# A change to a kernel

A Trainium2 kernel in raw Bass. Each change is traced through the code before it is run; then its result is given, and at the end why.

## The inputs

From the reference program:

~~~python
D_MODEL = 2048
BATCH = 1
SEQ = 256
DEPTH = 1
GRID_W = 64
CTX_LEN = 256
MIX_W = D_MODEL
GDN_W = MIX_W // 2
HYENA_W = MIX_W - GDN_W
GDN_HEADS = 8
GDN_HEAD_DIM = GDN_W // GDN_HEADS
GDN_CONV = 5
GDN_CHUNK = 64
HYENA_CONV = 3
HYENA_EMB = 33
HYENA_FILTER_W = 64
HYENA_DECAY_TARGET = 1e-2
HYENA_FAST_PCT = 0.3
HYENA_SLOW_PCT = 1.5
D_FF = ((8 * D_MODEL // 3 + 255) // 256) * 256
EPS = 1e-6
COL_K = 0
COL_V = COL_K + GDN_W
COL_Q = COL_V + GDN_W
COL_BETA = COL_Q + GDN_W
COL_Z = COL_BETA + 4 * GDN_HEADS
COL_HY = COL_Z + GDN_W
IN_COLS = COL_HY + 3 * HYENA_W
kernel_name = "hybrid_gdn_hyena_prefix_dit_block"
~~~

The reference program's inputs, by name, type and shape:

~~~text
x: float32 [1, 256, 2048]
c: float32 [1, 2048]
ctx: float32 [1, 256, 2048]
c_ctx: float32 [2048]
w_mod: float32 [1, 2048, 12288]
b_mod: float32 [1, 12288]
norm_pre_mix: float32 [1, 2048]
norm_post_mix: float32 [1, 2048]
norm_pre_ffn: float32 [1, 2048]
norm_post_ffn: float32 [1, 2048]
w_in: float32 [1, 2048, 7200]
conv_qkv: float32 [1, 5, 3072]
a_log: float32 [1, 2, 8]
dt_bias: float32 [1, 2, 8]
gdn_norm: float32 [1, 128]
conv_hy: float32 [1, 3, 3072]
conv_hy_b: float32 [1, 3072]
filt_w1: float32 [1, 33, 64]
filt_b1: float32 [1, 64]
filt_freq1: float32 [1, 64]
filt_w2: float32 [1, 64, 64]
filt_b2: float32 [1, 64]
filt_freq2: float32 [1, 64]
filt_w3: float32 [1, 64, 64]
filt_b3: float32 [1, 64]
filt_freq3: float32 [1, 64]
filt_w4: float32 [1, 64, 2048]
hyena_bias: float32 [1, 1024]
w_out: float32 [1, 2048, 2048]
w_gate: float32 [1, 2048, 5632]
w_up: float32 [1, 2048, 5632]
w_down: float32 [1, 5632, 2048]
~~~

## The kernel

This version passes the check below. Parts that the changes do not touch are left out, as marked.

~~~python
from contextlib import ExitStack
import numpy as np
import concourse.bass as bass
from concourse import mybir
F32 = mybir.dt.float32
F32R = mybir.dt.float32r
BF16 = mybir.dt.bfloat16
I32 = mybir.dt.int32
ALU = mybir.AluOpType
ACT = mybir.ActivationFunctionType
P = 128
D = 2048
KT_N = D // P
# ... lines 14 to 19 left out
HY_CH = 1024
# ... lines 21 to 25 left out
FW = 64
# ... lines 27 to 29 left out
TILE = 2048
# ... lines 31 to 39 left out
class Stream:
# ... lines 41 to 65 left out
    def at(self, t):
        p = next(p for p in reversed(list(self.phases.values())) if t >= p.base)
        return p, (t - p.base) // p.n, (t - p.base) % p.n
# ... lines 69 to 81 left out
    def landed(self, p, i, j):
        s = p.raw[j]
        before = sum(1 for t in range(p.base) if self.raw[t] == s)
# ... lines 85 to 88 left out
def host_constants():
# ... lines 90 to 95 left out
    c["c_lev"] = np.concatenate([pairs, blocks]).transpose(1, 0, 2).astype(f).copy()
    c["c_sq"] = np.stack([i == j, i <= j, i >= j, np.ones((P, P), bool)]).transpose(1, 0, 2).astype(f).copy()
    t = np.arange(SEQ, dtype=np.float64)[:, None]
    w = 2 * np.pi * (np.arange(SEQ, dtype=np.float64)[None, :] + 0.5) / (2 * SEQ)
    C, S = np.cos(t * w), np.sin(t * w)
    tile = lambda a: a.astype(f).reshape(2, P, SEQ).transpose(1, 0, 2)
    c["c_dft"] = np.stack([tile(C), tile(S), tile(C.T / SEQ), tile(-S.T / SEQ)], axis=1).copy()
# ... lines 103 to 108 left out
    c["c_pos"] = z.T.copy()
    hi, lo = np.log(1e-2) / 0.3, np.log(1e-2) / 1.5
    deltas = np.abs(np.linspace(lo, hi, HY_CH, dtype=f))
    win = np.exp(-t01[:, None] * deltas[None, :]).astype(f)
    c["c_win"] = win.reshape(2, P, HY_CH).transpose(1, 0, 2).copy()
    return c
def build(nc, A, out):
    ctx = ExitStack()
    with ctx:
        base0 = (nc.sbuf_base + 63) // 64 * 64
        KB = 1024
        def at(name, kb, shape, dt=F32):
            return nc.alloc_sbuf_tensor_at(name, shape, dt, offset=base0 + int(kb * KB))
        def sem(name):
            return ctx.enter_context(nc.semaphore(name))
        hh = at("h_hi", 0, [P, KT_N, TOK], F32R)
        hl = at("h_lo", 32, [P, KT_N, TOK], F32R)
        raw = [at(f"w_raw{s}", 64 + 8 * s, [P, TILE]) for s in range(RAW_SLOTS)]
        whi = [at(f"w_hi{s}", 88 + 8 * s, [P, TILE], F32R) for s in range(SPLIT_SLOTS)]
        wlo = [at(f"w_lo{s}", 104 + 8 * s, [P, TILE], F32R) for s in range(SPLIT_SLOTS)]
        whi.append(at("w_hi_extra", 156, [P, TILE], F32R))
        wlo.append(at("w_lo_extra", 132, [P, TILE], F32R))
        lev = at("lev", 120, [P, 13, P], BF16)
        levf = at("lev_f32", 140, [P, 13, P])
# ... lines 133 to 143 left out
        hv = [at(f"head_vectors{u}", kb, [P, 7 * NCHUNK * 2]) for u, kb in enumerate((131, 205.0625))]
# ... lines 145 to 156 left out
        utok = at("u_tok", 148, [P, 2, HY_CH])
# ... lines 158 to 163 left out
        bA, bM, bY, bDT, bD, bBeta = (at(n, G0_ + 1 + 2 * q, [P, NCHUNK, P])
                                      for q, n in enumerate(("A", "M", "YT", "DT", "D", "beta_rows")))
        ex = at("decay_kq", G0_ + 13, [P, 2, P])
        ktok, vtok, kT, qe = ([at(f"{n}{u}", G0_ + 14 + 8 * u + 2 * q, [P, NCHUNK, P]) for u in range(2)]
                              for q, n in enumerate(("k_tok", "v_tok", "k_T", "qe")))
        bZ = [at(f"Z{d}", G0_ + 30 + 2 * d, [P, NCHUNK, P]) for d in range(2)]
        att, bS, vt = ([at(f"{n}{d}", G0_ + 34 + 2 * q + d, [P, 2, P]) for d in range(2)] for q, n in enumerate(("attn", "S", "v_new")))
# ... lines 171 to 174 left out
        ssb = at("sumsq_o", 205.375, [P, 4, 2])
        xc = at("xc", 156, [P, KT_N, TOK])
        xsq = at("x_sq", 188, [P, 4, TOK])
        rr = at("rms", 192, [P, 3, TOK])
# ... lines 179 to 186 stand in the diff
        mtile_o = [at(f"w_mod_tile_o{s}", 188 + 8 * s, [P, TILE]) for s in range(2)]
        macc_d = at("w_mod_sum_d", 22, [P, 512])
        mpiece_d = [at(f"w_mod_piece_d{s}", 24 + 2 * s, [P, 512]) for s in range(4)]
        gb = at("gate_rows", 188, [P, 3, TOK])
        filt = at("filt", 8, [P, 2, 2 * HY_CH])
        dft_f = at("dft_front", 24, [P, 2, 2, SEQ])
        fm = at("filter_mlp", 28, [FW, 4, SEQ])
        hb0 = at("hy_bias", 36, [1, HY_CH])
        fw = at("filter_w", 40, [FW, 3 * FW + 2 * HY_CH])
        ab = at("taps_sum_diff", 48, [P, 2, 2, HY_CH])
        kri_f = [at(f"k_re_im_front{part}", kb, [P, 2, 4, SEQ]) for part, kb in enumerate((132, 148))]
        win = at("window", 80, [P, 2, HY_CH])
        fv = at("filter_v", 207.0625, [FW, 8])
        kri = at("k_re_im", 32, [P, KT_N, TOK])[:, :, SEQ:]
        dft = at("dft", 80, [P, 4, 2, SEQ])
        pp = [[at(f"prod{part}{f}", kb, [P, HY_CH]) for f, kb in enumerate(kbs)]
              for part, kbs in enumerate(((162.0625, 166.0625), (170.0625, 179.0625)))]
# ... lines 204 to 227 left out
        G = [ctx.enter_context(nc.psum_tensor(f"g{i}", [P, 512], F32)) for i in range(6)]
        O = [ctx.enter_context(nc.psum_tensor(f"o{i}", [P, 512], F32)) for i in range(2)]
        GA = Phase("gates", 1, 1, [2], [1])
        H0, Hf = Phase("head0", 3, 1, [0, 1, 0]), Phase("heads_first", 6, 1, [1, 0] * 3, [1, 0] * 3)
# ... lines 232 to 237 left out
        st = Stream([GA, H0, Hf, H, HT, W0, W, Fa0, Fa, Fb, DN])
        st.plan()
        N_CONST = 10
        in_order = lambda a, p, first: (A[a], [first + j for j in range(p.n)], p.n)
        of_heads = lambda h: [7 * (h + 1) + j for j in range(3)] + [7 * h + j for j in range(3, 6)]
        src = {"gates": in_order("w_gates_t", GA, 0), "head0": in_order("w_heads_t", H0, 0),
               "heads_first": (A["w_heads_t"], of_heads(0), 0), "heads": (A["w_heads_t"], of_heads(1) + of_heads(2), 14),
               "heads_tail": (A["w_heads_t"], [7 * HEADS - 4, 7 * HEADS - 3, 7 * HEADS - 2] + [7 * h + 6 for h in range(HEADS)], 0),
# ... lines 246 to 249 left out
        kri_d = nc.dram_tensor("k_re_im_spilled", (P, KT_N, SEQ), F32, kind="Internal").ap()
        size = lambda p, j: 4 * P * DN_PARTS[j % 3] if p is DN else TILE
        landed = [sem(f"raw_landed{s}") for s in range(RAW_SLOTS)]
        hi_ready, lo_ready, w_used = sem("w_hi_ready"), sem("w_lo_ready"), sem("w_tile_used")
# ... lines 254 to 260 stand in the diff
        first_landed, first_used = sem("mod_first_landed"), sem("mod_first_used")
        mtile_done, macc_used = sem("mod_late_piece_done"), sem("mod_sum_used")
        scal_ready, hx_ready, h_hi, h_lo = sem("scales_ready"), sem("h_ctx_scaled"), sem("h_hi_ready"), sem("h_lo_ready")
        gates_act, gates_dve, gates_t = sem("gates_act"), sem("gates_dve"), sem("gates_pe")
        evac, taps_done, tanh_st, silu_done = sem("head_tile_out"), sem("conv_taps_done"), sem("conv_tanh"), sem("silu_done")
        z_tanh, zs_done, uh_t, uh_out = sem("z_tanh"), sem("z_silu_done"), sem("uh_transposed"), sem("uh_out")
        inv_pe, inv_act, inv_dve = sem("inverse_pe"), sem("inverse_act"), sem("inverse_dve")
        beta_rows, att_done = sem("beta_rows"), sem("attention_done")
        scan_pe, scan_act, scan_dve = ([sem(f"scan_{n}_{m}") for m in "fb"] for n in ("pe", "act", "dve"))
        o_pe, o_act, o_dve = sem("o_pe"), sem("o_act"), sem("o_dve")
        filt_in, filt_in2, fl_pe, fl_act, fl_dve = (sem("filter_mlp_in"), sem("filter_in"), sem("filter_pe"), sem("filter_act"),
                                                    sem("filter_dve"))
        kri_out, kri_in, dft_in = sem("k_re_im_stored"), sem("k_re_im_back"), sem("dft_back")
        hy_u, hy_p, hy_b, hy_y = sem("hyena_transformed"), sem("hyena_products"), sem("hyena_back"), sem("hyena_out")
        y_hi, y_lo, mix_hi, mix_lo = sem("hyena_hi"), sem("hyena_lo"), sem("mix_hi_ready"), sem("mix_lo_ready")
        wo_free, wo_sq, wo_sum, post1 = sem("out_bank_free"), sem("out_sq"), sem("out_sq_used"), sem("res_done")
        r_ln, r_exp, r_done, h2_s = sem("rms2_log_ready"), sem("rms2_first_ready"), sem("rms2_ready"), sem("h2_scaled")
        s2_sq, s2_sum, h2_f, h2_hi, h2_lo = sem("res_sq"), sem("res_sq_used"), sem("h2_f32"), sem("h2_hi"), sem("h2_lo")
        ff_half, ff_gate = sem("ff_half_out"), sem("ff_gate_summed")
        ff_silu, ff_act, ff_hi, ff_lo = sem("ff_silu"), sem("ff_act"), sem("ff_hi"), sem("ff_lo")
        dn_free, dn_sq, dn_y, dn_r = sem("down_banks_free"), sem("down_sq"), sem("down_last_out"), sem("down_rms_ready")
        dn_t, fin = sem("down_turned"), sem("result_ready")
        LV = range(1, 7)
        STEPS = {"ip": ["tok", "dec", "kT", "qT", "kk", "u"] + [x for l in LV for x in (f"Y{l}", f"UT{l}", f"U{l}") if x != "U6"],
                 "ia": ["lf", "vt", "sq", "e2", "e1", "qn", "kT", "qT", "qe"] + [f"Y{l}" for l in LV],
                 "iv": ["hv", "nr", "kt", "A", "U0", "ag"] + [x for l in LV for x in (f"M{l}", f"DT{l}", f"D{l}")] + ["Z"],
                 "sp": ["z0", "s0", "k1", "z1", "s1", "k2", "z2", "s2", "k3", "z3"],
# ... lines 288 to 303 left out
        def w_sp(e, d, h, name):
            wait_step(e, scan_pe[d], "sp", h, name)
# ... lines 306 to 359 left out
        def split_hi(e, p, i, j):
            e.wait_ge(landed[p.raw[j]], st.landed(p, i, j))
            n = size(p, j)
            e.copy(whi[p.split[j]][:, :n], raw[p.raw[j]][:, :n]).then_inc(hi_ready, 1)
        def split_lo(e, p, i, j):
            e.wait_ge(hi_ready, st.tile(p, i, j) + 1)
            n = size(p, j)
            e.tensor_tensor(wlo[p.split[j]][:, :n], raw[p.raw[j]][:, :n], whi[p.split[j]][:, :n].bitcast(F32),
                            ALU.subtract).then_inc(lo_ready, 1)
        def refill(e, split, p, i, j):
            e.wait_ge(w_used, st.tile(p, i, j) + 1)
            for u in st.refill(p, i, j):
                split(e, *u)
        def tile_done(e, p, i, j):
            e.wait_ge(w_used, st.tile(p, i, j) + 1)
        def tile_ready(e, p, i, j):
            e.wait_ge(hi_ready, st.tile(p, i, j) + 1)
            e.wait_ge(lo_ready, st.tile(p, i, j) + 1)
# ... lines 378 to 404 left out
        def inverse_pe(pe, h, u, step):
# ... lines 406 to 419 left out
            elif step == "dec":
# ... lines 421 to 424 left out
            elif step == "kT":
# ... lines 426 to 428 left out
            elif step == "qT":
# ... lines 430 to 434 left out
            elif step == "kk":
# ... lines 436 to 440 left out
            elif step == "u":
# ... lines 442 to 447 left out
            elif step[0] == "Y":
# ... lines 449 to 454 left out
            elif step[:2] == "UT":
# ... lines 456 to 463 left out
        def scan_pe_(pe, h, u, step):
# ... lines 465 to 486 left out
            for d in BOTH:
# ... lines 488 to 491 left out
                elif step[0] == "k":
# ... lines 493 to 497 left out
                last.then_inc(scan_pe[d], 1)
        def uh_pe(pe, h, taps):
            pe.wait_ge(taps_done, taps)
# ... lines 501 to 506 stand in the diff
                tile_ready(pe, p, i, j)
                wait_count(pe, evac, tile_number(p, i, j) - 1)
            for k in range(k0, k1):
                last = mm3(pe, b[:, :n], p.split[j], k, hh[:, k, :n], hl[:, k, :n], k == 0, k == KT_N - 1)
            if k1 == KT_N:
                last.then_inc(w_used, 1)
        def filter_mlp_pe(pe, l):
            if l:
                pe.wait_ge(fl_act, l)
            else:
                pe.wait_ge(filt_in, 16 * 5)
            w, x = (fw[:, l * FW:(l + 1) * FW], fm[:, 0]) if l else (fw[0:EMB, 0:FW], fm[0:EMB, 3])
            pe.matmul(G[3][0:FW, 0:SEQ], w, x, start=True, stop=True).then_inc(fl_pe, 1)
        def filter_taps_pe(pe, s):
            t, n = s // 4, s % 4
            if s == 0:
                pe.wait_ge(fl_act, 3)
                pe.wait_ge(filt_in2, 16 * 4)
            if s >= 3:
                pe.wait_ge(fl_dve, s + 1)
            pe.matmul(G[3 + s % 3][:, :], fm[:, 0, t * P:(t + 1) * P], fw[:, 3 * FW + n * 512:3 * FW + (n + 1) * 512],
                      start=True, stop=True).then_inc(fl_pe, 1)
        def filter_dft_pe(pe, q, t):
            part, f, n = q // 4, (q // 2) % 2, q % 2
            if t == 0:
                if q == 0:
                    pe.wait_ge(fl_dve, 12)
                if q >= 3:
                    pe.wait_ge(fl_act, q + 1)
            last = pe.matmul(G[3 + q % 3][:, :], dft_f[:, part, t, f * P:(f + 1) * P], ab[:, part, t, n * 512:(n + 1) * 512],
# ... lines 537 to 563 left out
        def first_out_piece(pe, j, q):
            s = W0.split[j]
            if q == 0:
                tile_ready(pe, W0, 0, j)
                pe.wait_ge(evac, tile_number(W0, 0, j) - 1)
                pe.wait_ge(mix_lo, 1)
            for k in FIRST_OUT[4 * q:4 * q + 4]:
# ... lines 571 to 574 left out
                last = mm3(pe, O[s][:, :SEQ], s, k, mh[:, k], ml[:, k], k == 0, k == 7)
            if q == 3:
                last.then_inc(w_used, 1)
        def gates_pe(pe, slot):
            if slot == 1:
                pe.wait_ge(gates_dve, 2)
                for c in range(NCHUNK):
                    last = pe.transpose(G[0][:, c * 64:c * 64 + 48], gb[0:48, 0, c * P:(c + 1) * P], IDN[0:48, 0:48])
                last.then_inc(gates_t, 1)
            elif slot == 3:
                pe.wait_ge(gates_dve, 3)
                for d in range(2):
                    pe.matmul(G[1][:, d * 32:(d + 1) * 32], TRI[d], gt[:, :, 8 * d:8 * d + 8], start=True, stop=True)
                pe.matmul(G[2][:, 0:64], ONES, gt[:, :, :], start=True, stop=True).then_inc(gates_t, 1)
        def head_pe(pe, p, i, j0, g, u):
            def pr(n):
                t, q = (n // 8, n % 8) if n < 16 else (2 + (n - 16) // 4, (n - 16) % 4)
                w = 2 if n < 16 else 4
                head_piece(pe, p, i, j0 + t, HEAD_TILES[t], w * q, w * q + w)
# ... lines 594 to 603 left out
            uh(); pr(0); pr(1); scan("z0"); inv("tok"); scan("s0"); pr(2); scan("k1"); inv("dec"); scan("z1"); pr(3)
            scan("s1"); pr(4); scan("k2"); pr(5); inv("kT"); inv("qT"); scan("z2"); pr(6); inv("kk"); scan("o2")
# ... lines 606 to 610 left out
        def tail_pe(pe):
            g, u = HEADS - 1, 1
            def pr(n):
                if n < 44:
                    head_piece(pe, HT, 0, n // 4, TAIL_TILES[n // 4], 4 * (n % 4), 4 * (n % 4) + 4)
# ... lines 616 to 631 left out
            uh(); pr(0); scan("z0"); pr(1); scan("s0"); inv("tok"); scan("k1"); pr(2); scan("z1"); inv("dec"); scan("s1")
            pr(3); scan("k2"); pr(4); scan("z2"); pr(5); scan("s2"); pr(6); scan("k3"); inv("kT"); inv("qT"); pr(7)
            inv("kk"); scan("o2"); scan("z3"); pr(8); pr(9); inv("u"); scan("o3"); pr(10); inv("Y1"); pr(11); pr(12)
# ... lines 635 to 637 left out
            scan2("k1"); hu(2); scan2("z1"); pr(25); scan2("s1"); pr(26); hb(0); pr(27); scan2("k2"); pr(28); hu(3); pr(29)
            hu(4); scan2("z2"); pr(30); pr(31); scan2("s2"); pr(32); pr(33); scan2("k3"); hu(5); pr(34); pr(35)
            scan2("o2"); scan2("z3"); hu(6); pr(36); hu(7); scan2("o3"); pr(37); pr(38); hb(1); pr(39); pr(40); pr(41)
            pr(42); pr(43); hb(2); scan2("tr"); hb(3); pr(44); pr(45); pr(46); pr(47); pr(48); pr(49); pr(50); pr(51)
        @block.tensor
        def _(pe):
# ... lines 644 to 655 stand in the diff
                    if j < len(between):
                        between[j]()
            def rows_to_columns(m):
                pe.wait_ge(rows_out, m + 1)
                if m:
                    pe.wait_ge(mod_cols, m)
# ... lines 662 to 669 stand in the diff
            def squares(j):
                pe.wait_ge(xsq_done, j + 1)
                for kk in range(4):
                    last = pe.matmul(G[0][32 * kk:32 * kk + 32, :], ONES[:, 0:32], xsq[:, kk], start=(j == 0), stop=(j == 3))
# ... lines 674 to 684 left out
            def first_chunk(j):
                pe.wait_ge(first_landed, 16 * (j + 1))
                for kk in range(4):
                    last = pe.matmul(G[5][32 * kk:32 * kk + 32, :], cpad[:, 4 * j + kk], mraw_h[:, kk * 512:(kk + 1) * 512],
                                     start=(j == 0), stop=(j == 3))
                last.then_inc(first_used, 1)
            pe.wait_ge(cs_ready, 1)
            mlp(0)
            mlp(1)
            chunk(0, lambda: mlp(2), lambda: taps_(0, 3), lambda: taps_(3, 8), lambda: squares(0))
# ... lines 695 to 718 stand in the diff
            last.then_inc(rows_t, 1)
            head_pe(pe, Hf, 0, 0, 0, 0)
            with pe.Fori(0, H.iters) as i:
                head_pe(pe, H, i, 0, 2 * i + 1, 1)
                head_pe(pe, H, i, 6, 2 * i + 2, 0)
            tail_pe(pe)
            def out_tile(j):
                tile_ready(pe, W, 0, j)
                pe.wait_ge(wo_free, j + 3)
                for k in range(KT_N):
                    last = mm3(pe, O[j % 2][:, :SEQ], W.split[j], k, mh[:, k], ml[:, k], k == 0, k == KT_N - 1)
                last.then_inc(w_used, 1)
# ... lines 731 to 755 left out
            def ff_tiles(p, i, m0, j0=0):
                for j in range(j0, 4):
                    tile_ready(pe, p, i, j)
                    b = (O[0], O[1], G[2], G[3])[j]
# ... lines 760 to 762 left out
                    last.then_inc(w_used, 1)
            tile_ready(pe, Fa0, 0, 1)
            pe.wait_ge(ff_act, 1)
            for k in range(KT_N):
                pe.wait_ge(h2_lo, k + 1)
                for j in range(2):
                    last = mm_pair(pe, O[j], Fa0.split[j], k, h2[:, k], h2h[:, k], k == 0, k == KT_N - 1)
                    if k == KT_N - 1:
                        last.then_inc(w_used, 1)
# ... lines 772 to 776 left out
            for i in range(DN.iters):
                for j in range(DN.n):
                    n, q = DN_GROUP(i, j)
                    tile_ready(pe, DN, i, j)
                    if q == 0 and n < 2:
                        pe.wait_ge(ff_act, FF_T + n + 1)
                    elif q == 0:
# ... lines 784 to 786 left out
                    for kk in range(DN_PARTS[j % 3]):
                        k = DNK * (q // 3) + 4 * (q % 3) + kk
                        lo = flo[0][:, k] if k < 12 else flo[1][:, k - 12]
                        for t in range(2):
                            rows_ = slice(t * P, (t + 1) * P)
                            last = mm_tokens(pe, DN_BANKS[n % 2][t], DN.split[j], DN_PARTS[j % 3], kk, fhi[:, k, rows_],
                                             lo[:, rows_], k == 0, k == FF_T - 1)
                    last.then_inc(w_used, 1)
# ... lines 795 to 798 left out
            for m, b in enumerate(TURN_BANKS):
# ... lines 800 to 804 left out
        def inverse_act(act, h, u, step):
# ... lines 806 to 812 left out
            elif step == "be":
                w_iv(act, h - 1, "A")
# ... lines 815 to 819 left out
            elif step == "vt":
                w_ip(act, h, "tok")
                last = act.copy(vtok[u][:], chunks(Y))
            elif step == "sq":
# ... lines 824 to 827 left out
            elif step == "e2":
                wait_count(act, att_done, h)
                last = act.activation(ex[:], Z[:, 2 * P:4 * P].rearrange("p (c n) -> p c n", c=2), ACT.Exp)
            elif step == "e1":
                w_ip(act, h, "dec")
                last = act.activation(bA[:], chunks(Y), ACT.Exp)
            elif step == "qn":
# ... lines 835 to 839 left out
            elif step == "kT":
                w_ip(act, h, "kT")
                last = act.copy(kT[u][:], chunks(X))
            elif step == "qT":
                w_ip(act, h, "qT")
                last = act.copy(qT[:], chunks(Y, 2))
            elif step == "qe":
                last = act.copy(qe[u][:], chunks(Z))
# ... lines 848 to 851 left out
        def scan_act_(act, h, u, step):
# ... lines 853 to 859 left out
            for d in BOTH:
# ... lines 861 to 864 left out
                if n >= 2:
                    act.copy(vt[d][:, 1], F[d][:, at_chunk(0)]).then_inc(scan_act[d], 1)
        def uh_act(act, h):
            act.wait_ge(uh_t, h + 1)
            act.copy(utok[:, :, bass.ds(h * P, P)], OO[:, 2 * P:4 * P].rearrange("p (t n) -> p t n", t=2)).then_inc(uh_out, 1)
        def filter_sin(act, l):
            act.wait_ge(fl_dve, l + 1)
            act.activation(fm[:, 0], fm[:, 1], ACT.Sin).then_inc(fl_act, 1)
        def filter_evac(act, q):
            part, f, n = q // 4, (q // 2) % 2, q % 2
            act.wait_ge(fl_pe, 12 + q)
            act.copy(kri_f[part][:, f, 2 * n:2 * n + 2], G[3 + q % 3][:, :].rearrange("p (c n) -> p c n", c=2)).then_inc(fl_act, 1)
        @block.scalar
# ... lines 878 to 883 stand in the diff
                act.dma_start(xc[:, k:k + 4], A["xc_t"][:, k:k + 4]).then_inc(x_in, 16)
            def rows_evac(m):
# ... lines 886 to 892 stand in the diff
                    act.activation(xc[:, k, 0:SEQ], xc[:, k, 0:SEQ], ACT.Identity, bias=modc[:, 0, k:k + 1],
                                   scale=scal[:, 0, 0, k:k + 1])
                act.drain()
                for k in range(4 * i, 4 * i + 4):
                    act.wait_ge(hx_ready, k + 1)
                    act.copy(hh[:, k], xc[:, k]).then_inc(h_hi, 1)
# ... lines 899 to 916 left out
            filter_evac(act, 3)
            rows_evac(3)
            h_part(0)
# ... lines 920 to 935 stand in the diff
            act.activation(gb[32:48, 0], G[2][32:48, :TOK], ACT.Identity, bias=small[32:48, 1:2])
            act.activation(small[32:48, 4:5], small[32:48, 0:1], ACT.Exp)
            act.drain()
# ... lines 939 to 943 left out
            def evac_qkv(p, i, j, h, t, middle):
# ... lines 945 to 950 left out
                o, s = O[p.split[j]], 1 if t == 2 else 2
                view = o[:, :s * SEQ].rearrange("p (s n) -> p s n", s=s)
                act.copy(pre[:, 0:s, 2:2 + SEQ], view)
                act.activation(silu[t][:], view, ACT.Copy, scale=middle).then_inc(evac, 1)
            def evac_z(p, i, j, h):
                tile_done(act, p, i, j)
                wait_count(act, zs_done, h)
                act.copy(zbuf[:], O[p.split[j]][:, :SEQ]).then_inc(evac, 1)
# ... lines 959 to 962 left out
            def evac_hy(p, i, j, taps_before, dst, middle, bias):
                tile_done(act, p, i, j)
                act.wait_ge(taps_done, taps_before)
                o = O[p.split[j]][:, :SEQ]
                act.copy(pre[:, 0, 2:2 + SEQ], o)
# ... lines 968 to 976 left out
                act.activation(tabs[:, 3], tabs[:, 2], ACT.Exp)
                act.activation(tabs[:, 2], tabs[:, 2], ACT.Exp).then_inc(gates_act, 1)
            def first_act():
# ... lines 980 to 992 stand in the diff
                def rp():
                    if not (isinstance(g, int) and g == 0):
                        act.wait_ge(w_used, st.tile(p, i, j0))
                        split_hi(act, p, i, j0 + 1)
                def mc():
                    act.drain()
                    act.copy(mct[:].unsqueeze(1), taps[:, bass.ds(g + 1, 1), 2:15:5])
                    act.copy(hmct[:, 0:3].unsqueeze(1), hytaps[:, bass.ds(g, 1), 1:9:3])
                    act.copy(hmct[:, 3:6].unsqueeze(1), hybias[:, bass.ds(g, 1), :])
                    act.drain()
                def ev(t):
                    if t < 3:
                        evac_qkv(p, i, j0 + t, g + 1, t, mct[:, t:t + 1])
                    elif t == 3:
# ... lines 1007 to 1028 left out
            def tail_act():
                g, u = HEADS - 1, 1
                def re(t):
                    refill(act, split_hi, HT, 0, t)
                def ev(t):
                    if t == 0:
                        evac_z(HT, 0, t, g)
                    elif t < 3:
# ... lines 1037 to 1057 left out
                def mh_(h0, h1):
                    w_ov(act, h1 - 1, "mix")
                    tile_done(act, HT, 0, HT.n - 1)
                    act.copy(mh[:, h0:h1], mixf[:, h0:h1]).then_inc(mix_hi, 1)
                def yh(c):
                    tile_done(act, HT, 0, HT.n - 1)
                    act.wait_ge(hy_y, c + 1)
                    act.copy(mh[:, 8 + 2 * c:10 + 2 * c], x0[:, 2 * c:2 * c + 2]).then_inc(y_hi, 1)
                act.wait_ge(w_used, st.tile(HT, 0, 0))
                split_hi(act, HT, 0, 1)
# ... lines 1068 to 1081 left out
            def out_act(p, j, m):
# ... lines 1083 to 1086 left out
                act.activation(osq[:, j % 2], O[j % 2][:, :SEQ], ACT.Square).then_inc(wo_sq, 1)
# ... lines 1088 to 1093 left out
            def out_last(j):
# ... lines 1095 to 1097 left out
                act.activation(osq[:, j], O[j][:, :SEQ], ACT.Square).then_inc(wo_sq, 1)
# ... lines 1099 to 1103 left out
            def res_squares(k0, k1):
                act.wait_ge(post1, k1)
                if k1 > 8:
                    act.wait_ge(s2_sum, k1 - 8)
                act.activation(xsq2[:, k0 % 8:(k1 - 1) % 8 + 1], xres[:, k0:k1], ACT.Square).then_inc(s2_sq, 1)
# ... lines 1109 to 1134 left out
            def ff_act_(p, i, m0):
                for u in range(2):
# ... lines 1137 to 1139 left out
                    act.copy(gs[:, u], gate[:, SEQ:]).then_inc(ff_half, 1)
# ... lines 1141 to 1144 left out
                    act.copy(uh[:, u], up[:, SEQ:]).then_inc(ff_half, 1)
                    refill(act, split_hi, p, i, 2 * u + 1)
                    act.wait_ge(ff_act, m + 3)
                    act.copy(fhi[:, bass.ds(m, 1), :], fa[:, u:u + 1]).then_inc(ff_hi, 1)
# ... lines 1149 to 1201 left out
        def modulation(v, n, chunks, count, bank):
            v.wait_ge(macc_used, count)
# ... lines 1204 to 1309 left out
        def filter_mlp_dve(v, l):
            v.wait_ge(fl_pe, l + 1)
            v.tensor_scalar(fm[:, 1], G[3][0:FW, 0:SEQ], fv[:, 2 * l:2 * l + 1], fv[:, 2 * l + 1:2 * l + 2], addv, mulv)
# ... lines 1313 to 1320 left out
            v.tensor_scalar(fm[:, 1], fm[:, 1], PI_IN, -PI_IN, ALU.min, ALU.max).then_inc(fl_dve, 1)
        def filter_taps_dve(v, s):
            t, n = s // 4, s % 4
            v.wait_ge(fl_pe, 4 + s)
            v.tensor_tensor(filt[:, t, n * 512:(n + 1) * 512], G[3 + s % 3][:, :], win[:, t, (n % 2) * 512:(n % 2 + 1) * 512],
                            mulv).then_inc(fl_dve, 1)
        def filter_sums_dve(v):
            v.drain()
            v.tensor_tensor(filt[0:1, 0, 0:HY_CH], filt[0:1, 0, 0:HY_CH], hb0[:], addv)
            v.memset(filt[0:1, 0, HY_CH:], 0.0)
            v.drain()
            for t in range(2):
                v.tensor_tensor(ab[:, 0, t], filt[:, t, 0:HY_CH], filt[:, t, HY_CH:], addv)
                last = v.tensor_tensor(ab[:, 1, t], filt[:, t, HY_CH:], filt[:, t, 0:HY_CH], subv)
            last.then_inc(fl_dve, 1)
        @block.vector
        def _(v):
            v.memset(small[:, 9:10], EPS)
            v.memset(cpad[:], 0.0)
# ... lines 1340 to 1349 left out
            v.tensor_copy(cpad[:, :, 0:2], cvec[:, 2].rearrange("p (k q) -> p k q", q=2)).then_inc(cs_ready, 1)
            def mod_columns(m):
                c0 = 4 * (m // 2) + 16 * (m % 2)
                v.wait_ge(rows_t, m + 1)
                v.tensor_tensor(modc[:, :, c0:c0 + 4], G[1][:, 0:8].rearrange("p (b q) -> p q b", q=2),
                                bmod[:, c0:c0 + 4].unsqueeze(1).broadcast_to([P, 2, 4]), addv).then_inc(mod_cols, 1)
            def h_scales(i):
# ... lines 1357 to 1360 left out
                last.then_inc(scal_ready, 1)
# ... lines 1362 to 1365 left out
            def h_rest(i):
                for k in range(4 * i, 4 * i + 4):
                    v.wait_ge(h_hi, k + 1)
                    v.tensor_tensor(hl[:, k], xc[:, k], hh[:, k].bitcast(F32), subv).then_inc(h_lo, 1)
            for l in range(3):
# ... lines 1371 to 1379 stand in the diff
            v.tensor_scalar(rr[:, 1], G[2][:, :], 1.0 / D, EPS, mulv, addv)
            v.drain()
            newton(v, rr[:, 0], rr[:, 1], rr[:, 2])
# ... lines 1383 to 1385 left out
            mod_columns(2)
            h_scales(0)
            h_rest(0)
# ... lines 1389 to 1404 stand in the diff
            v.wait_ge(gates_act, 1)
            v.tensor_scalar(gb[0:16, 0], gb[0:16, 0], 0.5, 0.5, mulv, addv)
            v.scalar_tensor_tensor(out=gb[32:48, 1], in0=gb[32:48, 0], scalar=0.0, in1=gb[32:48, 1], op0=ALU.max, op1=addv)
# ... lines 1408 to 1431 left out
            def gates_dve2(slot):
                if slot == 1:
                    v.wait_ge(gates_t, 1)
                    g0 = G[0][:, 0:256].rearrange("p (c n) -> p c n", c=NCHUNK)
                    v.tensor_copy(gt[:], g0[:, :, 32:48]).then_inc(gates_dve, 1)
                    v.tensor_copy(tabs[:, BETA], g0[:, :, 0:16])
                elif slot == 3:
                    v.wait_ge(gates_t, 2)
                    v.tensor_copy(tabs[:, EG].rearrange("p c (d h) -> p d c h", d=2),
                                  G[1][:, 0:64].rearrange("p (d c h) -> p d c h", d=2, c=NCHUNK))
                    v.drain()
                    gl = G[2][:, 0:64].rearrange("p (c n) -> p c n", c=NCHUNK)
                    v.tensor_tensor(tabs[:, E_REM], gl, tabs[:, EG], subv)
                    v.tensor_copy(tabs[:, E_LAST], gl).then_inc(gates_dve, 1)
                elif slot == 5:
                    v.wait_ge(gates_act, 2)
                    v.scalar_tensor_tensor(out=tabs[:, NEG_BETA_EG], in0=tabs[:, NEG_BETA_EG], scalar=-1.0, in1=tabs[:, BETA],
                                           op0=mulv, op1=mulv)
                    v.tensor_scalar(tabs[:, HALF_BETA], tabs[:, BETA], 0.5, None, mulv)
# ... lines 1451 to 1463 stand in the diff
                def re(t):
                    refill(v, split_lo, p, i, j0 + t)
                def rp():
                    if not (isinstance(g, int) and g == 0):
                        v.wait_ge(w_used, st.tile(p, i, j0))
                        split_lo(v, p, i, j0 + 1)
# ... lines 1470 to 1474 left out
                def cv(t):
                    if t < 3:
                        conv_qkv(p, i, j0 + t, t, ct)
                    elif t == 4:
# ... lines 1479 to 1492 left out
                def pc(k0, k1):
                    head_pieces(v, 0 if p is Hf else i + 1 - u, u, k0, k1)
# ... lines 1495 to 1497 left out
                inv("nr"); scan("S1"); inv("kt"); inv("bb"); scan("v2"); scan("w2"); rp(); pc(5, 7); inv("A"); inv("U0")
# ... lines 1499 to 1504 left out
            def tail_dve():
                g, u = HEADS - 1, 1
                def re(t):
                    refill(v, split_lo, HT, 0, t)
                def cv(t):
                    if t == 1:
                        conv_hy(HT, 0, t, cx1[:], lambda q: hytaps[:, g, q:q + 1])
                    elif t == 2:
# ... lines 1513 to 1548 left out
                v.wait_ge(w_used, st.tile(HT, 0, 0))
                split_lo(v, HT, 0, 1)
                inv("hv"); scan("v0"); scan("S0"); scan("v1"); scan("w1"); scan("v2"); scan("S1"); scan("w2"); inv("nr")
                scan("S2"); inv("kt"); inv("bb"); scan("v3"); scan("w3"); re(0); inv("A"); inv("U0"); re(1); inv("ag")
# ... lines 1553 to 1605 left out
            def h2_rms(k0, k1):
                v.wait_ge(h2_s, k0 // 4 + 1)
                v.tensor_tensor(h2f[:, k0:k1], h2f[:, k0:k1], mid(r2[:, 0], k1 - k0), mulv).then_inc(h2_f, k1 - k0)
            def h2_rest(k0, k1):
                for k in range(k0, k1):
# ... lines 1611 to 1624 left out
            def ff_dve(p, i, m0, lo, l0):
                for u in range(2):
                    m = m0 + 2 * i + u
                    gate, up = ((O[0], O[1]), (G[2], G[3]))[u]
                    v.wait_ge(ff_half, 2 * m + 1)
                    v.tensor_tensor(gs[:, u], gate[:, :SEQ], gs[:, u], addv).then_inc(ff_gate, 1)
                    refill(v, split_lo, p, i, 2 * u)
                    v.wait_ge(ff_half, 2 * m + 2)
                    v.tensor_tensor(uh[:, u], up[:, :SEQ], uh[:, u], addv)
                    refill(v, split_lo, p, i, 2 * u + 1)
# ... lines 1635 to 1646 left out
            for i in range(DN.iters):
                for j in range(DN.n):
                    n, q = DN_GROUP(i, j)
                    refill(v, split_lo, DN, i, j)
# ... lines 1651 to 1672 left out
            for m, b in enumerate(TURN_BANKS):
# ... lines 1674 to 1678 left out
        def _(g):
            def piece(n, k):
                return A["w_mod_t"][4 * n + k // 4][:, k % 4 * 512:(k % 4 + 1) * 512]
# ... lines 1682 to 1684 left out
                    s = piece_slot(u, k)
                    g.dma_start(mpiece_h[s][:], piece(13 + h, k)).then_inc(mpiece_landed[s], 16)
            g.dma_start(fw[0:EMB, 0:FW], A["filt_w1"]).then_inc(filt_in, 16)
            g.dma_start(fm[0:EMB, 3], A["c_pos"]).then_inc(filt_in, 16)
# ... lines 1689 to 1698 stand in the diff
            g.dma_start(taps[:], A["conv_qkv_t"]).then_inc(consts_in, 16)
            g.dma_start(hytaps[:], A["conv_hy_t"]).then_inc(consts_in, 16)
            g.dma_start(hybias[:], A["conv_hy_b_t"]).then_inc(consts_in, 16)
            g.dma_start(small[32:48, 0:1], A["a_log_t"]).then_inc(consts_in, 16)
            g.dma_start(small[32:48, 1:2], A["dt_bias_t"]).then_inc(consts_in, 16)
# ... lines 1704 to 1709 stand in the diff
                g.dma_start(mraw_h[:], A["w_mod_t"][48 + j]).then_inc(first_landed, 16)
            g.wait_ge(first_used, 4)
            head_load(0, 0)
            with g.Fori(0, H.iters) as i:
# ... lines 1714 to 1716 left out
            by_pairs = A["w_mod_t"].rearrange("(c g) p (h f) -> g h p c f", g=4, h=2)
# ... lines 1718 to 1729 left out
        def _(sp):
            def load(p, i, j):
                n = st.free(st.raw, p, i, j)
                if n is not None:
                    sp.wait_ge(lo_ready, n)
                if p is DN:
                    (n, q), m = DN_GROUP(i, j), P * DN_PARTS[j % 3]
                    rows_ = A["w_down_t"].rearrange("(g n b) p f -> g b p n f", n=4, b=4)[n, q // 3]
                    sp.dma_start(raw[p.raw[j]][:, :4 * m].rearrange("p (n f) -> p n f", n=4),
                                 rows_[:, :, 4 * P * (q % 3):4 * P * (q % 3) + m]).then_inc(landed[p.raw[j]], 16)
                    return
                a, first, step = src[p.name]
                sp.dma_start(raw[p.raw[j]][:], a[step * i + first[j]]).then_inc(landed[p.raw[j]], 16)
            def stream(p):
                if p.iters <= 2:
                    for i in range(p.iters):
                        for j in range(p.n):
                            if p is HT and j == 4:
                                sp.wait_ge(macc_used, HEADS - 1)
                                sp.dma_start(dft[:], A["c_dft"]).then_inc(dft_in, 16)
                                tile_done(sp, H, 2, 7)
                                sp.wait_ge(kri_out, 32)
                                sp.dma_start(kri, kri_d).then_inc(kri_in, 16)
                            if p is W and j == 2:
                                sp.wait_ge(hy_b, 4)
                            if p is Fa0 and j == 2:
                                tile_done(sp, HT, 0, HT.n - 1)
                                sp.wait_ge(hy_p, 8)
                                sp.dma_start(xres[:], A["xres_t"]).then_inc(res_in, 16)
                            load(p, i, j)
                else:
                    with sp.Fori(0, p.iters) as i:
# ... lines 1762 to 1777 stand in the diff
            for p in (Hf, H, HT, W0):
                stream(p)
            stream(W)
            j = W.n - 1
            sp.wait_ge(landed[W.raw[j]], st.landed(W, 0, j))
            for p in (Fa0, Fa, Fb, DN):
                stream(p)
            for m in range(KT_N):
                sp.wait_ge(fin, m + 1)
                sp.dma_start(out[m], res[:, m]).then_inc(stored, 16)
            sp.wait_ge(stored, 16 * KT_N)
def layouts(inputs):
# ... lines 1790 to 1798 left out
    a["w_mod_t"] = c(wm.reshape(4, 4, P, 24, 512).transpose(3, 0, 2, 1, 4).reshape(96, P, TILE))
# ... lines 1800 to 1809 left out
    a["w_heads_t"] = c(np.stack(parts, 1).reshape(56, P, TILE))
    a["w_out_t"] = blocks(f("w_out")[0])
    a["w_ff_t"] = c(np.stack([blocks(f("w_gate")[0]), blocks(f("w_up")[0])], 1).reshape(88, P, TILE))
# ... lines 1813 to 1829 left out
    for n in ("filt_w1", "filt_w2", "filt_w3", "filt_w4"):
# ... lines 1831 to 1833 left out
    a["hyena_bias"] = f("hyena_bias")
# ... lines 1835 to 1848 left out
~~~

## The check

Each version is built for the chip and then run in the instruction-level simulator with its race detector on. The run must end, and the outputs must be finite and agree with the reference within bounds. A version can fail by a data race, a semaphore race, a deadlock, NaN or inf, wrong values, a read of memory that it has not written, or a refusal by the build. The simulator fills memory that was never written with NaN and refuses most reads of bytes that still belong to an earlier tile.

## Change 1, to the kernel above

~~~diff
--- before.py
+++ after.py
@@ -179,8 +179,9 @@
         rows = at("mod_rows", 198, [P, TOK])
         cpad = at("c_padded", 201.0625, [P, KT_N, 32])
         sel = at("row_select", 203.0625, [P, 2])
-        mraw = [at(f"w_mod_raw{s}", kb, [P, TILE]) for s, kb in enumerate((88, 104, 96, 112, 64, 72))]
+        mraw = [at(f"w_mod_raw{s}", kb, [P, TILE]) for s, kb in enumerate((88, 104, 96, 112, 64, 72, 140, 188, 24))]
         mraw_h = at("w_mod_raw_h", 80, [P, TILE])
+        MOD_SLOT = [0, 1, 2, 3, 4, 5, 0, 1, 2, 3] + [4, 5, 6, 0, 1] * 3 + [7, 5, 6, 8, 7, 5, 6]
         macc_h = at("w_mod_sum_h", 80, [P, 512])
         mpiece_h = [at(f"w_mod_piece_h{s}", 82 + 2 * s, [P, 512]) for s in range(3)]
         macc_o = at("w_mod_sum_o", 148, [P, 4, 512])
@@ -254,7 +255,8 @@
         c_in, consts_in, x_in, res_in, stored = sem("c_in"), sem("consts_in"), sem("x_in"), sem("res_in"), sem("stored")
         cs_ready, cs_act, xsq_done, xsum_done, xn_done = sem("c_ready"), sem("c_act"), sem("x_squared"), sem("x_summed"), sem("x_normed")
         xsq_used, xsum_rows = sem("x_sq_used"), sem("x_sum_rows")
-        mod_landed = [sem(f"mod_landed{s}") for s in range(6)]
+        mod_landed = [sem(f"mod_landed{s}") for s in range(len(mraw))]
+        lev_ready = sem("lev_ready")
         mod_used, rows_out, rows_t, mod_cols = sem("mod_tile_used"), sem("mod_rows_out"), sem("mod_rows_t"), sem("mod_cols")
         mpiece_landed, mtile_landed, dpiece_landed = ([sem(f"mod_{n}_landed{s}") for s in range(c)]
                                                       for n, c in (("head", 3), ("out", 2), ("down", 4)))
@@ -501,6 +503,8 @@
             for t in range(2):
                 last = pe.transpose(OO[:, at_chunk(2 + t)], cx1[:, at_chunk(t)], IDN)
             last.then_inc(uh_t, 1)
+        def mod_bank(m):
+            return O[1] if m % 2 else O[0] if m < 4 else G[0]
         def head_piece(pe, p, i, j, kind, k0, k1):
             n, b = TOK if kind in "kv" else SEQ, O[p.split[j]]
             if k0 == 0:
@@ -644,12 +648,13 @@
             def chunk(m, *between):
                 for j in range(4):
                     t = 4 * m + j
-                    pe.wait_ge(mod_landed[t % 6], 16 * (t // 6 + 1))
+                    s = MOD_SLOT[t]
+                    pe.wait_ge(mod_landed[s], 16 * MOD_SLOT[:t + 1].count(s))
                     if j == 0 and m >= 2:
                         pe.wait_ge(rows_out, m - 1)
                     for kk in range(4):
-                        last = pe.matmul(O[m % 2][32 * kk:32 * kk + 32, :], cpad[:, 4 * j + kk],
-                                         mraw[t % 6][:, kk * 512:(kk + 1) * 512], start=(j == 0), stop=(j == 3))
+                        last = pe.matmul(mod_bank(m)[32 * kk:32 * kk + 32, :], cpad[:, 4 * j + kk],
+                                         mraw[s][:, kk * 512:(kk + 1) * 512], start=(j == 0), stop=(j == 3))
                     last.then_inc(mod_used, 1)
                     if j == 1 and m:
                         rows_to_columns(m - 1)
@@ -662,8 +667,10 @@
                 for b in range(4):
                     last = pe.matmul(G[1][:, b * 2:(b + 1) * 2], rows[:, b * P:(b + 1) * P], sel[:], start=True, stop=True)
                 last.then_inc(rows_t, 1)
-            def gates_part(i):
-                for k in range(4 * i, 4 * i + 4):
+            def gates_part(k0, k1):
+                if k0 == 0:
+                    tile_ready(pe, GA, 0, 0)
+                for k in range(k0, k1):
                     pe.wait_ge(h_lo, k + 1)
                     last = mm3(pe, G[2][:, :TOK], GA.split[0], k, hh[:, k, :], hl[:, k, :], k == 0, k == KT_N - 1)
                 return last
@@ -695,24 +702,23 @@
             chunk(1, lambda: squares(1), lambda: squares(2), lambda: squares(3), squares_sum)
             for m in range(2, 6):
                 chunk(m, *(lambda n=n: spectrum(n) for n in range(4 * m - 8, 4 * m - 4)))
-            for m in range(6, 8):
-                chunk(m)
+            chunk(6, *(lambda k=k: gates_part(k, k + 2) for k in range(0, 8, 2)))
+            chunk(7, lambda: None, lambda: None, lambda: gates_part(8, 10), lambda: gates_part(10, 12))
             rows_to_columns(7)
-            tile_ready(pe, GA, 0, 0)
-            for i in range(4):
-                last = gates_part(i)
-            last.then_inc(w_used, 1)
-            head_piece(pe, H0, 0, 0, "k", 0, 8)
+            head_piece(pe, H0, 0, 0, "k", 0, 12)
+            gates_part(12, KT_N).then_inc(w_used, 1)
+            head_piece(pe, H0, 0, 0, "k", 12, KT_N)
             first_chunk(0)
-            head_piece(pe, H0, 0, 0, "k", 8, KT_N)
+            head_piece(pe, H0, 0, 1, "v", 0, 8)
+            gates_pe(pe, 1)
+            head_piece(pe, H0, 0, 1, "v", 8, 12)
+            gates_pe(pe, 3)
+            head_piece(pe, H0, 0, 1, "v", 12, KT_N)
             first_chunk(1)
-            gates_pe(pe, 1)
-            head_piece(pe, H0, 0, 1, "v", 0, 8)
-            gates_pe(pe, 3)
+            head_piece(pe, H0, 0, 2, "q", 0, 8)
             first_chunk(2)
-            head_piece(pe, H0, 0, 1, "v", 8, KT_N)
+            head_piece(pe, H0, 0, 2, "q", 8, KT_N)
             first_chunk(3)
-            head_piece(pe, H0, 0, 2, "q", 0, KT_N)
             pe.wait_ge(rows_out, 9)
             for b in range(4):
                 last = pe.matmul(G[4][:, b * 2:(b + 1) * 2], rows[:, b * P:(b + 1) * P], sel[:], start=True, stop=True)
@@ -878,6 +884,10 @@
         def _(act):
             act.dma_start(cvec[:, 0], A["c_t"]).then_inc(c_in, 16)
             act.dma_start(sq[:], A["c_sq"]).then_inc(c_in, 16)
+            act.dma_start(fw[:, 3 * FW:3 * FW + 2 * HY_CH], A["filt_w4"]).then_inc(filt_in2, 16)
+            act.dma_start(hb0[:], A["hyena_bias"]).then_inc(filt_in2, 16)
+            act.dma_start(win[:], A["c_win"]).then_inc(filt_in2, 16)
+            act.dma_start(dft_f[:], A["c_dft"][:, 0:2]).then_inc(filt_in2, 16)
             act.wait_ge(c_in, 32)
             act.activation(cvec[:, 1], cvec[:, 0], ACT.Tanh, scale=0.5).then_inc(cs_act, 1)
             for k in range(0, KT_N, 4):
@@ -886,7 +896,7 @@
                 act.wait_ge(mod_used, 4 * m + 4)
                 if m:
                     act.wait_ge(rows_t, m)
-                act.copy(rows[:], O[m % 2][:, :]).then_inc(rows_out, 1)
+                act.copy(rows[:], mod_bank(m)[:, :]).then_inc(rows_out, 1)
             def h_part(i):
                 act.wait_ge(scal_ready, i + 1)
                 for k in range(4 * i, 4 * i + 4):
@@ -920,16 +930,16 @@
             filter_evac(act, 4)
             filter_evac(act, 5)
             rows_evac(4)
+            split_hi(act, GA, 0, 0)
             h_part(1)
             filter_evac(act, 6)
             filter_evac(act, 7)
             rows_evac(5)
+            h_part(2)
             rows_evac(6)
-            h_part(2)
+            split_hi(act, H0, 0, 0)
             rows_evac(7)
-            split_hi(act, GA, 0, 0)
             h_part(3)
-            split_hi(act, H0, 0, 0)
             refill(act, split_hi, GA, 0, 0)
             act.wait_ge(gates_dve, 1)
             act.activation(gb[0:16, 0], G[2][0:16, :TOK], ACT.Tanh, scale=0.5)
@@ -980,13 +990,12 @@
                 for t in range(3):
                     refill(act, split_hi, H0, 0, t)
                     evac_qkv(H0, 0, t, 0, t, taps[:, 0, 5 * t + 2:5 * t + 3])
-                    if t == 1:
-                        act.wait_ge(rows_t, 8)
-                        act.wait_ge(first_used, 4)
-                        act.copy(rows[:], G[5][:, :]).then_inc(rows_out, 1)
                     conv_tanh(0, t)
                     if t == 0:
                         gates_act2()
+                act.wait_ge(rows_t, 8)
+                act.wait_ge(first_used, 4)
+                act.copy(rows[:], G[5][:, :]).then_inc(rows_out, 1)
             def head_act(p, i, j0, g, u):
                 def re(t):
                     refill(act, split_hi, p, i, j0 + t)
@@ -1371,9 +1380,9 @@
                 filter_mlp_dve(v, l)
             for s in range(8):
                 filter_taps_dve(v, s)
+            v.wait_ge(consts_in, 16 * N_CONST)
+            v.tensor_copy(lev[:], levf[:]).then_inc(lev_ready, 1)
             filter_sums_dve(v)
-            v.wait_ge(consts_in, 16 * N_CONST)
-            v.tensor_copy(lev[:], levf[:])
             v.tensor_scalar(small[:, 3:4], small[:, 2:3], 0.5, None, mulv)
             mod_columns(0)
             v.wait_ge(xsum_done, 1)
@@ -1389,16 +1398,16 @@
             mod_columns(3)
             h_scales(1)
             mod_columns(4)
+            split_lo(v, GA, 0, 0)
             h_rest(1)
             mod_columns(5)
             h_scales(2)
+            h_rest(2)
             mod_columns(6)
-            h_rest(2)
+            split_lo(v, H0, 0, 0)
             mod_columns(7)
-            split_lo(v, GA, 0, 0)
             h_scales(3)
             h_rest(3)
-            split_lo(v, H0, 0, 0)
             v.drain()
             v.memset(gb[0:48], 0.0).then_inc(gates_dve, 1)
             refill(v, split_lo, GA, 0, 0)
@@ -1451,13 +1460,15 @@
                     v.tensor_tensor(tabs[:, BETA_GAP, :, 0:HEADS], tabs[:, BETA, :, 0:HEADS], tabs[:, BETA, :, HEADS:], subv)
                     v.memset(tabs[:, BETA_GAP, :, HEADS:], 0.0)
             def first_dve():
+                gates_dve2(1)
                 for t in range(3):
                     refill(v, split_lo, H0, 0, t)
                     conv_qkv(H0, 0, t, t, taps[:, 0])
                     if t == 0:
-                        gates_dve2(1)
+                        gates_dve2(3)
                     conv_silu(0, t)
-                    gates_dve2((3, 5, None)[t])
+                    if t == 0:
+                        gates_dve2(5)
                 v.wait_ge(rows_t, 9)
                 v.tensor_tensor(modc[:, 0, 48:52], G[4][:, 0:8:2], bmod[:, 48:52], addv)
             def head_dve(p, i, j0, g, u):
@@ -1689,10 +1700,6 @@
             g.dma_start(fv[:], A["filt_v"]).then_inc(filt_in, 16)
             g.dma_start(fw[:, FW:2 * FW], A["filt_w2"]).then_inc(filt_in, 16)
             g.dma_start(fw[:, 2 * FW:3 * FW], A["filt_w3"]).then_inc(filt_in, 16)
-            g.dma_start(fw[:, 3 * FW:3 * FW + 2 * HY_CH], A["filt_w4"]).then_inc(filt_in2, 16)
-            g.dma_start(hb0[:], A["hyena_bias"]).then_inc(filt_in2, 16)
-            g.dma_start(win[:], A["c_win"]).then_inc(filt_in2, 16)
-            g.dma_start(dft_f[:], A["c_dft"][:, 0:2]).then_inc(filt_in2, 16)
             g.dma_start(vec[:], A["norms_t"]).then_inc(consts_in, 16)
             g.dma_start(bmod[:], A["b_mod_t"]).then_inc(consts_in, 16)
             g.dma_start(levf[:], A["c_lev"]).then_inc(consts_in, 16)
@@ -1704,6 +1711,7 @@
             g.dma_start(small[:, 2:3], A["gdn_norm_t"]).then_inc(consts_in, 16)
             g.dma_start(small[:, 3:4], A["gdn_norm_t"]).then_inc(consts_in, 16)
             g.wait_ge(lo_ready, 1)
+            g.wait_ge(mod_used, 32)
             for j in range(4):
                 if j:
                     g.wait_ge(first_used, j)
@@ -1762,16 +1770,28 @@
                         for j in range(p.n):
                             load(p, i, j)
             def mod_load(t):
-                if t >= 6:
-                    sp.wait_ge(mod_used, t - 5)
-                sp.dma_start(mraw[t % 6][:], A["w_mod_t"][4 * (t // 8) + 16 * (t // 4 % 2) + t % 4]).then_inc(mod_landed[t % 6], 16)
+                s = MOD_SLOT[t]
+                before = [u for u in range(t) if MOD_SLOT[u] == s]
+                if before:
+                    sp.wait_ge(mod_used, before[-1] + 1)
+                if t == 12:
+                    sp.wait_ge(lev_ready, 1)
+                elif t == 25:
+                    sp.wait_ge(scal_ready, 1)
+                elif t == 28:
+                    sp.wait_ge(fl_act, 11)
+                sp.dma_start(mraw[s][:], A["w_mod_t"][4 * (t // 8) + 16 * (t // 4 % 2) + t % 4]).then_inc(mod_landed[s], 16)
             sp.wait_ge(c_in, 32)
             for t in range(32):
                 mod_load(t)
-            sp.wait_ge(fl_dve, 11)
-            stream(GA)
-            sp.wait_ge(mod_used, 30)
-            stream(H0)
+                if t == 15:
+                    sp.wait_ge(fl_dve, 11)
+                    load(GA, 0, 0)
+                elif t == 25:
+                    load(H0, 0, 0)
+            sp.wait_ge(mod_used, 31)
+            load(H0, 0, 1)
+            load(H0, 0, 2)
             sp.wait_ge(fl_act, 11)
             for part in range(2):
                 sp.dma_start(kri_d[:, 8 * part:8 * part + 8], kri_f[part][:].rearrange("p f c n -> p (f c) n")).then_inc(kri_out, 16)
~~~

### Trace

1. The hunks in order:
   - SBUF table: `mraw` grows from six to nine slots (new at 140, 188 and 24 KB); `MOD_SLOT` maps 32 tiles.
   - Semaphores: nine `mod_landed`, and a new `lev_ready`.
   - `mod_bank(m)`: O[1] for odd m; O[0] for even m below 4; G[0] for m = 4 and 6.
   - PE `chunk` uses `MOD_SLOT` and `mod_bank`; `gates_part(k0, k1)` is interleaved into chunks 6 and 7; H0 pieces, `first_chunk` and `gates_pe` are reordered.
   - ACT issues the four `filt_in2` DMAs; `split_hi` of GA and H0 and `h_part(2)` move earlier; the G[5] evacuation moves after the loop.
   - DVE: `lev` copy moves earlier; `split_lo` of GA and H0 move earlier; gate slots move in `first_dve`.
   - Pool loses four DMAs and gains a wait on `mod_used` 32.
   - SP: `mod_load` has new waits; GA is loaded after t=15, H0 tile 0 after t=25, and H0 tiles 1 and 2 after `mod_used` 31.

2. Slots by hand. `MOD_SLOT` has 10 + 15 + 7 = 32 entries. Tiles 10..14, 15..19 and 20..24 each take slots 4, 5, 6, 0, 1; tiles 25..31 take 7, 5, 6, 8, 7, 5, 6. Last uses are slot 0 t=23, slot 1 t=24, slot 2 t=8, slot 3 t=9, slot 4 t=20, slot 5 t=30, slot 6 t=31, slot 7 t=29, slot 8 t=28. The PE wait is 16 times the occurrence count, e.g. t=20 waits for 64 on slot 4 (tiles 4, 10, 15, 20). Each reuse of a slot waits `mod_used` for the previous user, so one slot's semaphore never has two loads in flight. Reuse among mod tiles closes.

3. New slot 6, 140..148 KB. `levf` occupies 13*128*4 = 6656 bytes from 140 KB, and t=12 waits `lev_ready`, incremented by the copy that reads it. `kri_f` lies at 132..140 and 148..156. Anything at 146.5..148 would be declared in left-out lines. The DVE copy needs the filter taps run inside chunk 0 and the constants, neither of which needs t=12, so no cycle.

4. New slot 7, 188..196 KB, covers `xsq` and `rr[:, 0:2]`. t=25 waits `scal_ready` 1, produced by `h_scales(0)` after the norm and `mod_columns(2)`. Some of the uses of `rr` in between are in left-out lines, but they precede `h_scales(0)`. Later, `gb` at 188 is cleared after `h_rest(3)`, which follows ACT's `rows_evac(7)` with `mod_used` 32. Closed on the printed lines.

5. New slot 8, 24..32 KB, covers `dft_f` and `fm`. t=28 waits `fl_act` 11 = 3 sines + 8 evacuations, so the last spectrum matmul is complete. `h_part(3)` writes `hh` k=12..15 in the same bytes, after `rows_evac(7)`. Closed.

6. GA load. Raw slot 2 is 80..88 KB, the place of `win`. `sp.wait_ge(fl_dve, 11)` covers 3 + 8 DVE steps, the last readers of `win`. GA splits to whi[1] at 96 and wlo[1] at 112, mod slots 2 and 3, last read at t=9; ACT's `split_hi` follows `rows_evac(4)`, hence `mod_used` 20. Closed.

7. H0 tile 0 load. The list `[0, 1, 0]` puts tile 0 in raw slot 0 at 64..72 KB; the old wait for `mod_used` 30 fits, since old tiles 28 and 29 were the last in the buffers at 64 and 72. That same range is mod slot 4, whose last tile is t=20, read in chunk 5, j=0. The reader completes at `mod_used` = 21. Does SP know of 21 before `load(H0, 0, 0)`? Its waits up to there are: t=20 waits 16, t=21 waits 17, t=22 waits 18, t=23 waits 19, t=24 waits 20. t=25 has an empty `before` and waits only `scal_ready` 1. Then the load is issued. The largest value waited for is 20, so tile 19 is used and tile 20 need not be.

8. Could `scal_ready` 1 carry the order? `h_scales(0)` follows `mod_columns(2)`, which waits `rows_t` 3. That comes from `rows_to_columns(2)`, run in chunk 3 after j=1, when `mod_used` is 14. It says nothing of tile 20. `mod_columns(3)` comes later in DVE order. `fl_dve` 11 is earlier still.

9. Could `load` itself carry it? It waits on `lo_ready` only if `st.free` returns a number. The body of `free` is left out; GA is the only stream tile before H0 and sits in raw slot 2, so slot 0 has no previous stream user. The mod tiles are not in the stream. Were it to ask for `lo_ready` 1, GA's `split_lo` after `mod_columns(4)` (`rows_t` 5, chunk 5 after j=1) would order tile 20, but nothing printed calls for that. The wait for 22 comes with t=26, after the H0 load; the wait for 31 precedes only tiles 1 and 2.

10. So the DMA write of `w_heads_t` into 64..72 KB is unordered with the PE reads of `mraw[4]` for tile 20. It is also unordered with the DMA that wrote tile 20: SP never waited for its landing, and the Trainium skill (DMA: Bandwidth & Descriptors) states that two DMAs on one queue do not order their writes. Bandwidth makes tile 20 likely used first in time, but that is timing, not a semaphore.

11. Remaining H0 loads: tile 1 in raw 1 at 72 is mod slot 5, last t=30, with wait 31: exact. Tile 2 in raw 0 waits on `lo_ready` through the slot's earlier tile. Splits of H0 tile 0 into either pair come after `rows_evac(6)`, `mod_used` 28, past t=23 and t=24.

12. PSUM. G[0] is first reused in chunk 4, after the squares of chunk 1; chunk 6 waits `rows_out` 5, the evacuation of chunk 4. H0 tile 0 in O[0] starts after chunk 2 was long evacuated; O[1] is entered after `rows_to_columns(7)` waited `rows_out` 8. G[2] keeps one open gate accumulation from k=0 to 15, and the matmuls between go to G[0], O[1], G[1] and O[0]. Closed.

13. Cycles. Chunk 6 needs `h_lo` up to 8, from `h_rest(1)`; chunk 7 needs up to 12, from `h_rest(2)`, whose scales need `rows_t` 6, issued in chunk 6 before its later pieces. ACT reaches `h_part(2)` after `rows_evac(5)`. The H0 split before `rows_evac(7)` needs a load issued after t=25. `gates_dve2(1)` needs `gates_t` 1, and PE reaches `gates_pe(1)` after H0 tile 1 k 0..8, whose split precedes `first_dve`. The final G[5] row copy needs `first_used` 4 and no later PE work. No cycle appears. `h_rest(2)` overwrites `ab` at 48..56 KB only after `h_hi` 9, which follows `filter_evac(7)` with `fl_pe` 19. Closed.

14. Weighing: the only fault met is the H0 tile 0 load against tile 20 in slot 4, wait 20 where 21 is needed. It is an absent happens-before edge on every schedule, though the values would probably come out right in time. The forecast is a data race in SBUF; the residual doubt is the left-out body of `free` and how the detector judges order.

Verdict before the run: it fails with a data race (chance of passing: 22 in 100).

### Result

The version failed with a data race.

~~~text
RaceCondition: Single-core race (core 0)
WRITE(w_raw0_51) without proper synchronization with prior op WRITE(w_mod_raw4_134) that updates mod_landed4 to 64, but this WRITE only waited on mod_landed4 >= 48. Both are SDMA packets (numbered per (queue, engine) ring, over the whole run, in the order their producers registered them): prior is packets on HWDGE queue of SP (qSPDynamicHW) engines 0,1,2,3,4,5,6,7,8,9,10,11,12,13,14,15 (#21 on engine 0); current is packets on HWDGE queue of SP (qSPDynamicHW) engines 0,1,2,3,4,5,6,7,8,9,10,11,12,13,14,15 (#27 on engine 0): same ring (engine 0), but no packet from #21 up to (not including) #27 c [cut]
Prior Instruction I-10915 :  SP DMACopy wait:S[mod_tile_used]>=16 out=[dt.float32@w_mod_raw4_134_set:[[2048, 128], [1, 2048]]] in=[dt.float32@in_w_mod_t_set+6291456:[[2048, 128], [1, 2048]]] queue=qSPDynamicHW mode=Copy oob_is_err=True cce_op=AluOpType.bypass single_packet=False ant_dge_precooked=True  update:S[mod_landed4]+=16
Current Instruction I-10926 :  SP DMACopy out=[dt.float32@w_raw0_51_set:[[2048, 128], [1, 2048]]] in=[dt.float32@in_w_heads_t_set:[[2048, 128], [1, 2048]]] queue=qSPDynamicHW mode=Copy oob_is_err=True cce_op=AluOpType.bypass single_packet=False ant_dge_precooked=True  update:S[raw_landed0]+=16
~~~

## Trying a fix

Step 7 found it: `w_raw0` is H0 tile 0's target, `mod_landed4` 64 is tile 20, the fourth in slot 4, and 48 is tile 15. The message is cut after the packet numbers. `load(H0, 0, 0)` needs `mod_used` 21 immediately before it.

~~~diff
--- before.py
+++ after.py
@@ -1789,4 +1789,5 @@
                     load(GA, 0, 0)
                 elif t == 25:
+                    sp.wait_ge(mod_used, 21)
                     load(H0, 0, 0)
             sp.wait_ge(mod_used, 31)
~~~

At `mod_used` 21 the PE has waited for `mod_landed4` 64 and finished reading tile 20, so both its write and its reads precede the H0 load. Tile 20 is already issued, and chunk 5's first tile needs neither H0 nor tiles 26 to 31, so no cycle appears. The printed waits for the other reused slots hold. The remaining risk is a hidden second race, likely around 140 or 188 KB, where some buffers and reads are left out. Chance of passing: 80 in 100.

The patched version passed the check.

The patched version passed, which confirms that `mod_used` 21 orders tile 20's landing and reads before the H0 load; it was not run on a chip. The patch cures the fault and keeps every part of the change. It gives up only an issue of that load before tile 20 is used: the next load, t=26, already waits for 22. The printed lines show no other place to mend.

## Why change 1 failed

The race check asks that a write be ordered after every earlier write and read of its bytes. The Trainium skill's page on DMA says the same for silicon: DMAs on one queue do not order their writes. Before the change `sp.wait_ge(mod_used, 30)` stood before `stream(H0)` and protected these bytes. A chip could mix the two tiles, or feed PE head weights as modulation weights; whether timing would expose it is not run.

The trace in hindsight. The forecast was right, by the true cause. Step 7 decided it, and its count recounts correctly. Step 8's 14 and step 10's two unordered DMA writes also hold; the check reported that write pair, and not the PE read against the load. Step 9 rested on the left-out body of `free`; the failure shows it added no wait that helps, and step 14's doubt about the detector is settled too. Steps 3 and 4 rested partly on left-out lines, as did step 11's `lo_ready` claim for tile 2 and step 13's order of H0 splits. The pass of the patched version shows the check raised nothing on those places.

To carry over. When a load moves earlier among ring loads whose slots share its bytes, find the last tile already issued into those bytes and compare its use count with the highest count the issuing queue has waited for. A wait on another semaphore serves as well, if what it waits for comes after that use. A new slot with no previous user adds no such wait.
